# A change to a kernel

A Trainium2 kernel in raw Bass. Each change is traced through the code before it is run; then its result is given, and at the end why.

## The inputs

From the reference program:

~~~python
D_MODEL = 1024
BATCH = 1
SEQ = 256
DEPTH = 1
DEC_BATCH = 1
DEC_SEQ = 1024
PAST_LEN = 512
GRID_W = 64
HEAD_DIM = 64
ATTN_SCALE = HEAD_DIM ** -0.5
EPS = 1e-6
NA_HEADS = 8
NA_WIDTH = NA_HEADS * HEAD_DIM
NA_KH = 8
NA_KW = 16
NA_QCB = 16
NA_KCB = 32
NA_NCB = GRID_W // NA_QCB
WA_Q_HEADS = 8
WA_KV_HEADS = 2
WA_GROUP = WA_Q_HEADS // WA_KV_HEADS
WA_WIDTH = WA_Q_HEADS * HEAD_DIM
WA_KV_WIDTH = WA_KV_HEADS * HEAD_DIM
WINDOW = 128
WA_BLOCK = 128
ROPE_HALF = HEAD_DIM // 2
ROPE_BASE = 10000.0
IN_SPLITS = (NA_WIDTH, NA_WIDTH, NA_WIDTH, NA_WIDTH,
             WA_WIDTH, WA_KV_WIDTH, WA_KV_WIDTH, WA_WIDTH,
             D_MODEL, D_MODEL)
D_IN = 4 * NA_WIDTH + 2 * WA_WIDTH + 2 * WA_KV_WIDTH + 2 * D_MODEL
kernel_name = "hybrid_natten_swa_diffusion_step"
_drawn_inputs = setup_inputs
def setup_inputs(seed: int = 0) -> dict:
    key = jax.random.key(seed)
    ks = jax.random.split(key, 20)
    f32 = jnp.float32
    nrm = lambda k, shp, s: jax.random.normal(k, shp, f32) * s
    return {
        "x_prompt": nrm(ks[0], (BATCH, SEQ, D_MODEL), 1.0),
        "x_sample": nrm(ks[1], (DEC_BATCH, DEC_SEQ, D_MODEL), 1.0),
        "cache_a_k": nrm(ks[2], (DEC_BATCH, DEPTH, PAST_LEN, NA_HEADS, HEAD_DIM), 1.0),
        "cache_a_v": nrm(ks[3], (DEC_BATCH, DEPTH, PAST_LEN, NA_HEADS, HEAD_DIM), 1.0),
        "cache_b_k": nrm(ks[4], (DEC_BATCH, DEPTH, PAST_LEN, WA_KV_HEADS, HEAD_DIM), 1.0),
        "cache_b_v": nrm(ks[5], (DEC_BATCH, DEPTH, PAST_LEN, WA_KV_HEADS, HEAD_DIM), 1.0),
        "c": nrm(ks[6], (DEC_BATCH, D_MODEL), 1.0),
        "c_ctx": nrm(ks[7], (D_MODEL,), 1.0),
        "w_ada": nrm(ks[8], (DEPTH, D_MODEL, 3 * D_MODEL), D_MODEL ** -0.5),
        "b_ada": nrm(ks[9], (DEPTH, 3 * D_MODEL), 0.02),
        "w_in": nrm(ks[10], (DEPTH, D_MODEL, D_IN), D_MODEL ** -0.5),
        "rpb_a": nrm(ks[11], (DEPTH, NA_HEADS, 2 * NA_KH - 1, 2 * NA_KW - 1), 0.1),
        "sink_b": nrm(ks[12], (DEPTH, WA_Q_HEADS), 0.5),
        "w_br_a": nrm(ks[13], (DEPTH, NA_WIDTH, D_MODEL), NA_WIDTH ** -0.5),
        "w_br_b": nrm(ks[14], (DEPTH, WA_WIDTH, D_MODEL), WA_WIDTH ** -0.5),
        "w_out": nrm(ks[15], (DEPTH, D_MODEL, D_MODEL), D_MODEL ** -0.5),
        "final_norm_g": 1.0 + nrm(ks[16], (D_MODEL,), 0.02),
    }
def setup_inputs(seed=0):
    import zlib
    import numpy as np
    out = dict(_drawn_inputs(seed))
    spreads = {}
    factors = {'cache_a_k': 3.364,
     'cache_a_v': 3.015,
     'cache_b_k': 3.808,
     'cache_b_v': 3.406,
     'rpb_a': 64.0,
     'sink_b': 28.856,
     'final_norm_g': 8.197}
    for name, (base, spread) in spreads.items():
        noise = np.random.default_rng([zlib.crc32(name.encode()), seed]).standard_normal(out[name].shape)
        drawn = base * np.exp(spread * noise) if base else spread * noise
        out[name] = __import__('jax').numpy.asarray(drawn.astype(out[name].dtype))
    for name, factor in factors.items():
        out[name] = (out[name] * factor).astype(out[name].dtype)
    return out
~~~

## The kernel

This version passes the check below. Parts that the changes do not touch are left out, as marked.

~~~python
from contextlib import ExitStack
import numpy as np
import concourse.bass as bass
from concourse import mybir
F32 = mybir.dt.float32
F32R = mybir.dt.float32r
ALU = mybir.AluOpType
ACT = mybir.ActivationFunctionType
AX = mybir.AxisListType
P = 128
D = 1024
KD = D // P
LAT, PROMPT = 1024, 256
TOK = LAT + PROMPT
# ... lines 15 to 17 left out
ROWS = LAT // GRID_W
NA_HEADS, NA_KH, NA_KW = 8, 8, 16
CB = 8
CW = GRID_W // CB
# ... lines 22 to 28 left out
EPS = 1e-6
QSCALE = -(HD ** -0.5)
# ... lines 31 to 38 left out
NU = len(UNITS)
ENDS = [3, 6, 10]
# ... lines 41 to 45 left out
def split_mm(eng, out, lhs, rhs, n_k):
    for k in range(n_k):
        for i, (a, b) in enumerate(((0, 0), (0, 1), (1, 0))):
            mm = eng.matmul(out, lhs(a, k), rhs(b, k), start=(k == 0 and i == 0), stop=(k == n_k - 1 and i == 2))
    return mm
def front(nc, io, block, left, right, right_later, ident, scol, hm, wv, wkb, wt, wraw, craw, w_in, w_hi, w_lo):
    def sem(name):
        return nc.alloc_semaphore(name=name)
    ccol, bcol, modf, ss, rms, rstd, epsc = left["ccol"], left["bcol"], left["modf"], left["ss"], left["rms"], left["rstd"], left["epsc"]
# ... lines 55 to 68 left out
    HW = VH * HD // 2
# ... lines 70 to 78 left out
    ENDS = [7, 6]
# ... lines 80 to 83 left out
        sem(n) for n in ("silu_done", "scl_done", "mod_hi", "mod_lo", "ada_used", "mod_mm", "mod_row", "mod_col", "mod_ready"))
    sq_done, rms_done, rstd_done, xn_done, xt_done = (
        sem(n) for n in ("sq_done", "rms_done", "rstd_done", "xn_done", "xt_done"))
    h_done, hi_done, lo_done, wv_hi, wv_lo, wk_hi, wk_lo = (
        sem(n) for n in ("h_done", "hi_done", "lo_done", "wv_hi", "wv_lo", "wk_hi", "wk_lo"))
    k_mm, k_raw, k_swp, k_cos, k_sin, k_rot, k_hi, k_lo, k_copy = (
        sem(n) for n in ("k_mm", "k_raw", "k_swp", "k_cos", "k_sin", "k_rot", "k_hi", "k_lo", "k_copy"))
    mm_done, v_hi, v_lo, v_copy, out_done = (sem(n) for n in ("v_mm", "v_hi", "v_lo", "v_copy", "out_done"))
    v_out = [sem(f"v_out{i}") for i in range(4)]
    wg_in = [sem(f"wg_in{i}") for i in range(2)]
    g_acc, g_mm, g_row = (sem(n) for n in ("g_acc", "g_mm", "g_row"))
# ... lines 95 to 120 left out
    def _(sp):
# ... lines 122 to 125 left out
        def load_ada(half, k):
# ... lines 127 to 129 left out
            sp.dma_start(ring(n), io["w_ada"][k * P:(k + 1) * P, half * D:(half + 1) * D]).then_inc(ring_in[n % RING], 16)
# ... lines 131 to 139 left out
        def load_gate(kg):
            if kg >= 2:
                sp.wait_ge(g_acc, 2 * (kg - 1))
            sp.dma_start(wgate(kg)[:, :], io["w_ada"][kg * P:(kg + 1) * P, 2 * D:3 * D]).then_inc(wg_in[kg % 2], 16)
# ... lines 144 to 174 left out
        sp.wait_ge(sq_done, XG[0][1])
# ... lines 176 to 214 left out
    def _(pool):
        pool.memset(scol[:, :, 2:4], 0.0).then_inc(const_set, 1)
        pool.memset(epsc[:, :], EPS).then_inc(const_set, 1)
# ... lines 218 to 222 left out
    def _(pe):
        def modulation(half, k):
            n = (SHIFT, SCALE)[half] + k
            end = k == ENDS[half]
            if (half, k) in SPLIT:
                j = SPLIT.index((half, k))
                pe.wait_ge(mod_lo, j + 1)
                for c in range(2):
                    for part in range(2):
                        mm = pe.matmul(v_ps[0:4, 2 * half + c, :], scl[:, k, :], mod_part(j, part)[:, c * 512:(c + 1) * 512],
                                       start=False, stop=(end and part == 1))
                    if end:
                        mm.then_inc(mod_mm, 1)
            else:
                ring_wait(pe, n)
                for c in range(2):
                    mm = pe.matmul(v_ps[0:4, 2 * half + c, :], scol[:, k, :], ring(n)[:, c * 512:(c + 1) * 512],
                                   start=(k == 0), stop=False)
            if not end:
                mm.then_inc(ada_used, 1)
        def columns(half):
            if half == 1:
                pe.wait_ge(mod_ready, 2)
            for b in range(KD):
# ... lines 247 to 249 left out
                mm = pe.transpose(mod_ps[:, 4 * blk:4 * blk + 4], modrow[:, b // 4, (b % 4) * P:(b % 4 + 1) * P],
                                  ident[0:4, 0:4])
            mm.then_inc(mod_col, 1)
        def transposed(i):
# ... lines 254 to 257 left out
            for t in range(XG[g][1]):
                mm = pe.transpose(t_ps[:, i % 2, t * P:(t + 1) * P], x(g)[:, t, k * P:(k + 1) * P], ident[:, :])
            mm.then_inc(xt_done, 1)
        def keys_chunk(g, k):
            t0, n = tokens(g)
            pe.wait_ge(lo_done, g * KD + k + 1)
            for i, (a, b) in enumerate(((0, 0), (0, 1), (1, 0))):
                mm = pe.matmul(k_ps[:, 0:n], wkb[:, a, k * P:(k + 1) * P], hm[:, b, k, t0:t0 + n],
                               start=(k == 0 and i == 0), stop=(k == KD - 1 and i == 2))
            if k == KD - 1:
                mm.then_inc(k_mm, 1)
        def value_unit(u):
            t, n = UNITS_V[u]
            pe.wait_ge(lo_done, KD * (1 if t < 4 else 2 if t < 8 else 3))
            if u == 0:
                for m, (k0, nk) in enumerate(VK):
                    pe.wait_ge(wv_lo, m + 1)
                    for k in range(k0, k0 + nk):
                        for i, (a, b) in enumerate(((0, 0), (0, 1), (1, 0))):
                            mm = pe.matmul(v_ps[:, 0, 0:HW], hm[:, a, k, 0:P], wv[:, b, k, 0:HW],
                                           start=(k == 0 and i == 0), stop=(k == KD - 1 and i == 2))
                mm.then_inc(mm_done, 1)
# ... lines 280 to 286 left out
        def gate_sum():
# ... lines 288 to 290 left out
            for c in range(2):
                for s in range(2):
                    mm = pe.matmul(t_ps[0:2, c, :], pick[:, 2 * s:2 * s + 2], gacc[:, s, c * 512:(c + 1) * 512],
                                   start=(s == 0), stop=(s == 1))
            mm.then_inc(g_mm, 1)
# ... lines 296 to 337 left out
    def _(act):
        def square(g, t):
# ... lines 340 to 342 left out
            if n > 0 and g > 0:
                act.wait_ge(sq_done, n)
            act.activation(x1[:, t, :] if g == 0 else junk[:, :], x(g)[:, t, :], ACT.Square, accum_out=ss[:, n:n + 1]).then_inc(sq_done, 1)
        def root(g):
            t0, n = XG[g]
            act.wait_ge(sq_done, t0 + n)
            act.activation(rms[:, t0:t0 + n], ss[:, t0:t0 + n], ACT.Sqrt, bias=epsc[:, 0:1], scale=1.0 / D
                           ).then_inc(rms_done, 1)
        def values_high(m):
            ring_wait(act, VALUES + m)
            act.activation(values_split(m, 0), values_raw(m), ACT.Copy).then_inc(wv_hi, 1)
        def modulate(i):
# ... lines 355 to 359 left out
            act.activation(h32[:, i % 2, 0:n], t_ps[:, i % 2, 0:n], ACT.Identity,
                           bias=modf[:, k, stream:stream + 1], scale=modf[:, KD + k, stream:stream + 1]
                           ).then_inc(h_done, 1)
        def keys(g):
# ... lines 364 to 371 left out
            act.activation((rot if g == 2 else raw)[:, 0:n], k_ps[:, 0:n], ACT.Copy).then_inc(k_raw, 1)
        def value(u):
# ... lines 374 to 377 left out
            if t >= 8:
                act.activation(vout[:, t - 8, n * HW:(n + 1) * HW], v_ps[:, u % 4, 0:HW], ACT.Copy).then_inc(v_copy, 1)
# ... lines 380 to 388 left out
        def mod_high(j):
            half, k = SPLIT[j]
            ring_wait(act, (SHIFT, SCALE)[half] + k)
            act.activation(mod_part(j, 0), ring((SHIFT, SCALE)[half] + k), ACT.Copy).then_inc(mod_hi, 1)
# ... lines 393 to 404 left out
        act.activation(wkb[:, 0, :], ring(KEYS), ACT.Copy).then_inc(wk_hi, 1)
# ... lines 406 to 408 left out
        act.activation(modrow[:, 0, :], v_ps[0:4, 2, :], ACT.Copy).then_inc(mod_row, 1)
# ... lines 410 to 441 left out
    def _(dve):
        def normalise(g):
            t0, n = XG[g]
            dve.wait_ge(rms_done, g + 1)
            dve.reciprocal(rstd[:, t0:t0 + n], rms[:, t0:t0 + n]).then_inc(rstd_done, 1)
# ... lines 447 to 469 left out
        def keys(g):
            t0, n = tokens(g)
            dve.wait_ge(k_raw, g + 1)
            if g < 2:
                dve.wait_ge(table_in, 32)
                dve.tensor_tensor(rot[:, :], raw[:, :], cos[:, t0:t0 + n], ALU.mult).then_inc(k_cos, 1)
                dve.stream_shuffle(swp[:, :], raw[:, :], SWAP16).then_inc(k_swp, 1)
                dve.wait_ge(k_swp, g + 1)
                dve.tensor_tensor(swp[:, :], swp[:, :], sin[:, t0:t0 + n], ALU.mult).then_inc(k_sin, 1)
                dve.wait_ge(k_sin, g + 1)
                dve.wait_ge(k_cos, g + 1)
                dve.tensor_tensor(rot[:, :], rot[:, :], swp[:, :], ALU.add).then_inc(k_rot, 1)
# ... lines 482 to 501 left out
        def gate_product(kg):
            dve.wait_ge(wg_in[kg % 2], 16 * (kg // 2 + 1))
            for s in range(2):
# ... lines 505 to 508 left out
                else:
                    dve.wait_ge(g_acc, 2 * (kg - 1) + s + 1)
                    dve.scalar_tensor_tensor(out=gacc[:, s, :], in0=wgate(kg)[:, :], scalar=scol[:, kg, s:s + 1],
                                             in1=gacc[:, s, :], op0=ALU.mult, op1=ALU.add).then_inc(g_acc, 1)
        mods = mod_ps[:, 0:8 * KD].rearrange("p (b s) -> p b s", s=4)
        bias = bcol[:, :].rearrange("p (b o) -> p b o", o=1)
# ... lines 515 to 524 left out
        for t in range(2, XG[0][1]):
            dve.tensor_tensor_reduce(x1[:, t, :], x0[:, t, :], x0[:, t, :], 1.0, 0.0, ALU.mult, ALU.add, ss[:, t:t + 1]
                                     ).then_inc(sq_done, 1)
# ... lines 528 to 538 left out
        dve.tensor_tensor(modf[:, 0:KD, :], modf[:, 0:KD, :], mods[:, 0:KD, 2:4], ALU.add).then_inc(mod_ready, 1)
# ... lines 540 to 548 left out
        dve.tensor_tensor(modf[:, KD:, :], modf[:, KD:, :], mods[:, KD:, 2:4], ALU.add).then_inc(mod_ready, 1)
# ... lines 550 to 577 left out
        for c in range(2):
            dve.tensor_tensor(grow[:, c * 512:(c + 1) * 512], t_ps[0:2, c, :], brow[c], ALU.add).then_inc(g_row, 1)
# ... lines 580 to 582 left out
def pairs(nc, io, block, hm, ident, wt, wraw, craw, w_in, w_hi, w_lo, tiles, own, counts, earlier_stage, branch, f=None):
    A = branch == "a"
    def sem(name):
        return nc.alloc_semaphore(name=f"{name}_{branch}")
# ... lines 587 to 609 left out
    NG = PROJ * 3
# ... lines 611 to 625 left out
    proj_done, xa, xd, x_used = sem("proj_done"), sem("xa"), sem("xd"), sem("x_used")
    vw_in, m1_done, o_out = sem("vw_in"), sem("m1_done"), sem("o_out")
    if A:
        comb_in = [sem("comb_in0"), sem("comb_in1")]
        ko_done, ko_out, q2_zero = (sem(n) for n in ("ko_done", "ko_out", "q2_zero"))
        stored, v_lo = earlier_stage
    else:
        const_in, band_in, kk_in, m3_done, esk_done, den_done = (
            sem(n) for n in ("const_in", "band_in", "kk_in", "m3_done", "esk_done", "den_done"))
        r_raw, r_swp, r_cos, r_sin, r_rot, nsk_done = (
            sem(n) for n in ("r_raw", "r_swp", "r_cos", "r_sin", "r_rot", "nsk_done"))
# ... lines 637 to 662 left out
        both = s_ps[:, 2 * t:2 * t + 2, :].rearrange("p a b -> p (a b)")
# ... lines 664 to 693 left out
    def _(sp):
# ... lines 695 to 700 left out
        def body(p, last):
# ... lines 702 to 720 left out
            def load_bias(h):
                sp.wait_ge(m_done, pb * 2 * STEPS)
                sp.dma_start(comb[:, h, :], io["bias"][2 * p + h]).then_inc(comb_in[h], 16)
# ... lines 724 to 773 left out
    def _(pe):
        def body(p, last):
            pb = p + base
            pe.wait_ge(exp_done, pb * 2 * STEPS)
            def project(n):
# ... lines 779 to 785 left out
                mm = split_mm(pe, s_ps[:, bank, 0:tn], lambda a, k: tile(i, a, k),
                              lambda b, k: hm[:, b, k, t0:t0 + tn], KD)
                mm.then_inc(proj_done, 1)
            def unit(u):
# ... lines 790 to 796 left out
                mm = split_mm(pe, d_ps[:, 0:n], lambda a, k: tile(i, a, k), lambda b, k: hm[:, b, k, t0:t0 + n], KD)
                mm.then_inc(d_done, 1)
            def score(s, t, out, rhs, head=None):
# ... lines 800 to 805 left out
                cols = lambda ap: ap[..., q0:q0 + P]
                pe.matmul(out, cols(q1[:, h, :]), rhs(h, slice(0, P)), start=True, stop=False)
                return pe.matmul(out, cols(q2[:, h, :]), rhs(h, slice(0, P)), start=False, stop=True)
            def scores(s):
# ... lines 810 to 824 left out
                for t in range(2):
                    if s == 0:
                        for head in range(2):
                            mm = score(s, t, prompt_scores(t, head), lambda h, r: kk[r, h, LAT:TOK], head)
# ... lines 829 to 831 left out
                    mm = score(s, t, near_bank(s, t), lambda h, r: kk[r, h, near])
                mm.then_inc(s_done, 1)
            def transposes(s, c):
# ... lines 835 to 839 left out
                for b, (kb, t) in enumerate(chunk_blocks(s)[c]):
                    mm = pe.transpose(t_ps[:, n % 2, b * P:(b + 1) * P], probs_block(s, t, kb), ident[:, :])
                mm.then_inc(t_done, 1)
            def weighted(s, half):
# ... lines 844 to 864 left out
                for n, (v, b0, c0, nb) in enumerate(work):
                    for part in range(2):
                        mm = pe.matmul(o_ps[:, c0 * P:(c0 + nb) * P], v, pt[:, part, b0 * P:(b0 + nb) * P],
# ... lines 868 to 871 left out
                mm.then_inc(pvb_done if half else pva_done, 1)
# ... lines 873 to 897 left out
    def _(act):
# ... lines 899 to 903 left out
        def body(p, last):
            pb = p + base
            def split_keys():
                act.wait_ge(craw_in, (loads(p) + 1) * 32)
                for h in range(2):
                    r0 = HD * h
                    act.activation(kc[r0:r0 + HD, h, :], craw[r0:r0 + HD, 0:PAST], ACT.Copy,
                                   scale=QSCALE if A else 1.0).then_inc(ckh, 1)
            def split_values():
                act.activation(vc[:, :, :, 0:HD],
                               craw[:, PAST:PAST + 4 * CH * HD].rearrange("p (b h c) -> p b h c", h=CH, c=HD),
                               ACT.Copy).then_inc(cvh, 1)
            def projected(n):
# ... lines 917 to 920 left out
                if A and n < 3:
                    sign = -1.0 if g == 2 else 1.0
                    act.activation(by_column(q1[0:HD, 0, :], g), rows(bank[0:HD, :], g), ACT.Copy, scale=sign).then_inc(xa, 1)
                    act.wait_ge(xd, p * 9 + 2 * n + 1)
                    act.activation(by_column(q1[0:HD, 1, :], g), rows(bank[HD:P, :], g), ACT.Copy, scale=sign).then_inc(xa, 1)
                elif A:
                    act.activation(by_column(kk[0:HD, 0, :], g), rows(bank[0:HD, :], g), ACT.Copy).then_inc(xa, 1)
                else:
# ... lines 929 to 932 left out
                    act.activation((rot if g == 2 else raw)[:, 0:tn], bank, ACT.Copy, scale=QSCALE).then_inc(r_raw, 1)
# ... lines 934 to 942 left out
            def high(s, chunks):
                for c in chunks:
                    n = chunk0[s] + c
                    cols = len(chunk_blocks(s)[c]) * P
# ... lines 947 to 953 left out
            def exps(s):
                for t in range(2):
                    n = pb * 2 * STEPS + 2 * s + t + 1
                    act.wait_ge(m_done, n)
                    if t == 0:
                        act.wait_ge(t_done, chunk_base(p) + (chunk0[s - 1] + min(2, chunks[s - 1]) if s > 0 else 0))
                        act.wait_ge(r_done, pb * STEPS + s)
                    if s == 0:
                        for h in range(2):
                            c = 2 * t + h
                            ex = act.activation(prompt_probs(t, h), prompt_scores(t, h), ACT.Exp, bias=mx[:, c:c + 1],
                                                scale=-1.0, accum_out=den[:, c:c + 1])
                            if h == 1:
                                ex.then_inc(exp_done, 1)
                            if not A:
                                es = act.activation(esk[:, c:c + 1], nsk[:, h:h + 1], ACT.Exp, bias=mx[:, c:c + 1],
                                                    scale=-1.0)
# ... lines 971 to 973 left out
                    act.activation(probs_run(s, t), scores_run(s, t), ACT.Exp, bias=mx[:, t:t + 1], scale=-1.0,
                                   accum_out=den[:, t:t + 1]).then_inc(exp_done, 1)
# ... lines 976 to 982 left out
            def gate(u):
# ... lines 984 to 988 left out
                act.activation(gst[:, u % 2, 0:n], d_ps[:, 0:n], ACT.Copy).then_inc(g_done, 1)
            def tile_high(n):
                i = SPLITS[n][0] if not (last and n == 3) else 2
                act.wait_ge(w_in, (p * TILES + BEFORE + n + 1) * 16)
                if A:
                    sem, value = [(proj_done, p * NG + 3), (proj_done, p * NG + 6), (d_done, pb * NU + ENDS[0]),
                                  (d_done, pb * NU + ENDS[1]), (d_done, pb * NU + ENDS[2])][n]
                else:
                    sem, value = [(d_done, pb * NU), (proj_done, p * NG + 3), (d_done, pb * NU + ENDS[0]),
                                  (d_done, pb * NU + ENDS[1 if last else 2])][n]
                act.wait_ge(sem, value)
# ... lines 1000 to 1005 left out
            def low_half(s):
# ... lines 1007 to 1011 left out
                cols = 4 * P if s == 0 else 2 * P
                if A and s == 0:
                    act.wait_ge(ko_out, (p + 1) * 16)
                act.activation(otmp[0:HD, 0:cols], o_ps[HD:P, 0:cols], ACT.Copy).then_inc(ot_done, 1)
# ... lines 1016 to 1070 left out
    def _(dve):
# ... lines 1072 to 1074 left out
        else:
            dve.wait_ge(sink_in, 16)
            dve.tensor_scalar(nsink[:, :], sink[:, :], -1.0, None, ALU.mult).then_inc(nsk_done, 1)
            dve.wait_ge(nsk_done, 1)
        def body(p, last):
# ... lines 1080 to 1082 left out
            def split_keys():
                for h in range(2):
                    r0, r1 = HD * h, HD * (1 - h)
                    dve.wait_ge(ckh, loads(p) * 2 + h + 1)
                    dve.scalar_tensor_tensor(out=kc[r1:r1 + HD, h, :], in0=craw[r0:r0 + HD, 0:PAST],
                                             scalar=QSCALE if A else 1.0, in1=kc[r0:r0 + HD, h, :].bitcast(F32),
                                             op0=ALU.mult, op1=ALU.subtract).then_inc(c_split, 1)
# ... lines 1090 to 1094 left out
            def projected(n):
# ... lines 1096 to 1100 left out
                if A and n < 3 and g == 2:
                    dve.tensor_scalar(q1[HD:P, 1, tok], bank[HD:P, :], -1.0, None, ALU.mult).then_inc(xd, 1)
                    dve.wait_ge(xa, p * 9 + 2 * n + 1)
                    dve.tensor_scalar(q1[HD:P, 0, tok], bank[0:HD, :], -1.0, None, ALU.mult).then_inc(xd, 1)
# ... lines 1105 to 1123 left out
                elif A:
# ... lines 1125 to 1127 left out
                    if g == 2:
                        dve.wait_ge(ko_out, p * 16)
                        dve.tensor_scalar(kout[:, :], bank, 1.0 / KEY_SCALE, None, ALU.mult).then_inc(ko_done, 1)
# ... lines 1131 to 1135 left out
                else:
                    dve.wait_ge(r_raw, p * 3 + n + 1)
                    if g < 2:
                        dve.wait_ge(const_in, 32)
                        dve.wait_ge(x_used, p * NG + n)
                        dve.tensor_tensor(rot[:, :], raw[:, :], cos[:, tok], ALU.mult).then_inc(r_cos, 1)
                        dve.stream_shuffle(swp[:, :], raw[:, :], SWAP16).then_inc(r_swp, 1)
                        dve.wait_ge(r_swp, p * 2 + g + 1)
                        dve.tensor_tensor(swp[:, :], swp[:, :], sin[:, tok], ALU.mult).then_inc(r_sin, 1)
                        dve.wait_ge(r_sin, p * 2 + g + 1)
                        dve.wait_ge(r_cos, p * 2 + g + 1)
                        dve.tensor_tensor(rot[:, :], rot[:, :], swp[:, :], ALU.add).then_inc(r_rot, 1)
# ... lines 1148 to 1156 left out
            def low(s, chunks):
                for c in chunks:
                    n = chunk0[s] + c
                    cols = len(chunk_blocks(s)[c]) * P
                    dve.wait_ge(hi_done, chunk_base(p) + n + 1)
                    dve.tensor_tensor(pt[:, 1, c * 512:c * 512 + cols], t_ps[:, n % 2, 0:cols],
                                      pt[:, 0, c * 512:c * 512 + cols].bitcast(F32), ALU.subtract).then_inc(lo_done, 1)
# ... lines 1164 to 1203 left out
            def normalise(s):
# ... lines 1205 to 1208 left out
                if A:
                    dve.reciprocal(rden[:, 0:n], den[:, 0:n]).then_inc(r_done, 1)
                else:
                    dve.wait_ge(esk_done, p * 2 * STEPS + 2 * s + 2)
                    dve.tensor_tensor(den2[:, 0:n], den[:, 0:n], esk[:, 0:n], ALU.add).then_inc(den_done, 1)
                    dve.wait_ge(den_done, p * STEPS + s + 1)
                    dve.reciprocal(rden[:, 0:n], den2[:, 0:n]).then_inc(r_done, 1)
                dve.wait_ge(r_done, pb * STEPS + s + 1)
# ... lines 1217 to 1240 left out
            def add_halves(s):
# ... lines 1242 to 1251 left out
                elif A:
                    h, j = (s - 1) // 4, (s - 1) % 4
                    dst = grid(ost[HD * h:HD * h + HD, :], 0, ROWS, 2 * CW * j, 2 * CW).rearrange("p r (t c) -> p t r c", t=2)
                    dve.tensor_tensor(dst, o_ps[0:HD, 0:2 * P].rearrange("p (t r c) -> p t r c", t=2, c=CW),
                                      otmp[0:HD, 0:2 * P].rearrange("p (t r c) -> p t r c", t=2, c=CW), ALU.add
                                      ).then_inc(o_done, 1)
                else:
                    for t in range(2):
                        last = dve.tensor_tensor(ost[HD * t:HD * t + HD, (s - 1) * P:s * P],
                                                 o_ps[0:HD, t * P:(t + 1) * P], otmp[0:HD, t * P:(t + 1) * P], ALU.add)
# ... lines 1262 to 1300 left out
CT = 256
PIECES = 4
GSLOTS = 4
CHUNKS_ = TOK // CT
WT = 2 * KD
def weight(f, m, part):
    return f["wb"][m][:, part, :] if m < KD else f["wo"][m - KD][:, part, :]
# ... lines 1308 to 1312 left out
def tile_high_f(act, f, m):
    act.wait_ge(f["w_in"][(m - 2) % 4], ((m - 2) // 4 + 1) * 16)
    act.activation(weight(f, m, 0), weight_raw(f, m), ACT.Copy).then_inc(f["w_hi"], 1)
# ... lines 1316 to 1319 left out
def load_first(sp, f, io, n):
    for which, d in enumerate(("gates_d", "o_d")):
        sp.dma_start(f["oz0"][:, n, which, :, :], io[d][2 * n:2 * n + 2, :, 0:CT].rearrange("b p t -> p b t")
# ... lines 1323 to 1326 left out
def first_gated(dve, f, n):
    oz0, og = f["oz0"], f["og"]
    dve.wait_ge(f["silu_done"], n + 1)
    dve.tensor_tensor(oz0[:, n, 1, :, :], oz0[:, n, 1, :, :], oz0[:, n, 0, :, :], ALU.mult).then_inc(f["og_prod"], 1)
# ... lines 1331 to 1335 left out
def finish_tables(nc, own):
    def sem(name):
        return nc.alloc_semaphore(name=f"{name}_f")
    f = dict(own)
    f["w_in"] = [sem(f"w_in{s}") for s in range(4)]
    f["first_in"] = [sem(f"first_in{n}") for n in range(PIECES)]
    for n in ("w_hi", "w_lo", "silu_done", "og_prod", "og_hi", "og_lo"):
        f[n] = sem(n)
    return f
def finish(nc, io, block, f, counts, w_lo, o_out_a, ko_out, o_out, x_used):
    def sem(name):
        return nc.alloc_semaphore(name=f"{name}_f")
    og, oz, oz0, gt, tp, mg, x, y, gate, gain = (
        f[n] for n in ("og", "oz", "oz0", "gt", "tp", "mg", "x", "y", "gate", "gain"))
    ss, rms, rstd, epsc = (f[n] for n in ("ss", "rms", "rstd", "epsc"))
    b_ps, y_ps, wb, wo = f["b_ps"], f["y_ps"], f["wb"], f["wo"]
# ... lines 1352 to 1355 left out
    g_out = [counts["g_out0"], counts["g_out1"]]
    oz_in = f["first_in"][0:2]
    gt_in = [sem(f"gt_in{s}") for s in range(GSLOTS)]
    sig_done, b_prod, summed, mg_hi, mg_lo = (sem(n) for n in ("sig", "b_prod", "summed", "mg_hi", "mg_lo"))
    b_done = [sem("b_done0"), sem("b_done1")]
    x_in, y_out = [sem("x_in0"), sem("x_in1")], [sem("y_out0"), sem("y_out1")]
    gate_in, gain_in, eps_set = sem("gate_in"), sem("gain_in"), sem("eps_set")
    y_mm, gated, res, sq_done, rms_done, r_done, y_done = (
        sem(n) for n in ("y_mm", "gated", "res", "sq", "rms", "r", "y"))
# ... lines 1365 to 1370 stand in the diff
            body(i, False, False)
        body(CHUNKS_ - 1, False, True)
    @block.sync
    def _(sp):
        def load_w(m):
            if m >= 6:
                wait_split(sp, f, m - 4)
            src = io["w_br"][m] if m < KD else io["w_out"][:, m - KD, :]
            sp.dma_start(weight_raw(f, m), src).then_inc(w_in[(m - 2) % 4], 16)
        def load_oz(i, n):
            tok = bass.ds(i * CT, CT)
# ... lines 1382 to 1384 left out
            for which in range(2):
                sp.dma_start(oz[:, n % 2, which, :, :], srcs[which]).then_inc(oz_in[n % 2], 16)
        def load_gt(i, j):
            src = io["gates_d"][8:24, :, bass.ds(i * CT, CT)].rearrange("(w j) p t -> j p w t", w=2)[j]
# ... lines 1389 to 1411 left out
        def body(i, first, last):
# ... lines 1413 to 1417 left out
            if first:
                load_w(WT - 1)
                sp.dma_start(gain[:, :], io["gain"].to_broadcast([P, D])).then_inc(gain_in, 16)
# ... lines 1421 to 1423 left out
            for e in range(2):
                src = io["x"][bass.ds(i * CT + e * P, P), :]
                if first:
                    wait_split(sp, f, WT - 2 + e)
                else:
                    sp.wait_ge(sq_done, i * 2 + e - 1)
                sp.dma_start(x[:, e, :], src).then_inc(x_in[e], 16)
            stream = io["gate_d"][bass.ds(i // (LAT // CT), 1), :].to_broadcast([P, D])
            if not first:
                sp.wait_ge(gated, i * 4)
            sp.dma_start(gate[:, :], stream).then_inc(gate_in, 16)
            if not last:
                load_oz(i + 1, 2)
                load_oz(i + 1, 3)
                for j in range(GSLOTS):
                    load_gt(i + 1, j)
# ... lines 1440 to 1450 stand in the diff
            act.wait_ge(oz_in[n % 2], ((i - 1) * (PIECES // 2) + n // 2 + 2) * 32)
            act.activation(oz[:, n % 2, 1, :, :], oz[:, n % 2, 1, :, :], ACT.Silu).then_inc(silu_done, 1)
        def sigmoid(i, j):
            g = gt[(j + 2) % GSLOTS]
            act.wait_ge(gt_in[j % GSLOTS], (i * (KD // GSLOTS) + j // GSLOTS + 1) * 16)
            act.activation(g[:, :, :], g[:, :, :], ACT.Sigmoid).then_inc(sig_done, 1)
        def root(i, e):
            act.wait_ge(res, i * 4 + 2 * e + 2)
            act.activation(x[:, e, :], y[:, e, :], ACT.Square, accum_out=ss[:, e:e + 1]).then_inc(sq_done, 1)
            act.wait_ge(sq_done, i * 2 + e + 1)
            act.activation(rms[:, e:e + 1], ss[:, e:e + 1], ACT.Sqrt, bias=epsc[:, 0:1], scale=1.0 / D
                           ).then_inc(rms_done, 1)
        act.wait_ge(eps_set, 1)
        def body(i, first, last):
            sigmoid(i, 0)
            sigmoid(i, 1)
            if not first:
                for e in range(2):
                    root(i - 1, e)
            for j in range(KD):
                if 0 < j < KD - 1:
                    sigmoid(i, j + 1)
                if first:
                    for m in EXTRA[j]:
                        tile_high_f(act, f, m)
                act.wait_ge(summed, i * KD + j + 1)
                act.activation(mg[:, 0, j, :], tp[:, j % 2, 0, :], ACT.Copy).then_inc(mg_hi, 1)
            if not last:
# ... lines 1479 to 1486 stand in the diff
        def og_low(i, n):
            pool.wait_ge(og_hi, i * PIECES + n + 1)
            pool.tensor_tensor(og[:, n, 1, :, :], oz[:, n % 2, 0, :, :], og[:, n, 0, :, :].bitcast(F32), ALU.subtract
                               ).then_inc(og_lo, 1)
        pool.memset(epsc[:, 0:1], EPS).then_inc(eps_set, 1)
        def body(i, first, last):
            for j in range(KD):
                pool.wait_ge(b_prod, (i * KD + j) * 2 + 2)
                pool.tensor_tensor(tp[:, j % 2, 0, :], tp[:, j % 2, 0, :], tp[:, j % 2, 1, :], ALU.add
                                   ).then_inc(summed, 1)
                pool.wait_ge(mg_hi, i * KD + j + 1)
                pool.tensor_tensor(mg[:, 1, j, :], tp[:, j % 2, 0, :], mg[:, 0, j, :].bitcast(F32), ALU.subtract
# ... lines 1499 to 1504 left out
    def _(pe):
        pe.wait_ge(exp_done, ALL * 2 * STEPS)
        def body(i, first, last):
            def branch(j, br):
# ... lines 1509 to 1516 left out
                split_mm(pe, b_ps[:, j % 2, br, 0:CT],
                         lambda a, k: wb[j][:, a, (4 * br + k) * P:(4 * br + k + 1) * P],
                         lambda b, k: og[:, 2 * br + k // 2, b, k % 2, :], 4).then_inc(b_done[br], 1)
            for j0 in range(0, KD, 2):
                if first and j0 == 0:
                    for br in range(2):
                        branch(0, br)
                        branch(1, br)
                    continue
                for j in range(j0, j0 + 2):
                    for br in range(2):
                        branch(j, br)
            if first:
# ... lines 1530 to 1539 stand in the diff
            for e in range(2):
                if first:
                    for k in range(KD):
                        pe.wait_ge(mg_lo, i * KD + k + 1)
                        wait_split(pe, f, KD + k)
                        for n in range(2):
                            output(e, n, k)
# ... lines 1547 to 1552 stand in the diff
                        output(e, n, k)
        turns(pe, body)
    @block.vector
    def _(dve):
        def gate_o(i, n):
            dve.wait_ge(silu_done, i * PIECES + n + 1)
            dve.tensor_tensor(oz[:, n % 2, 0, :, :], oz[:, n % 2, 0, :, :], oz[:, n % 2, 1, :, :], ALU.mult
                              ).then_inc(og_prod, 1)
            dve.wait_ge(og_prod, i * PIECES + n + 1)
            if n == 0:
                dve.wait_ge(b_done[1], i * KD)
            dve.tensor_copy(og[:, n, 0, :, :], oz[:, n % 2, 0, :, :]).then_inc(og_hi, 1)
        def scaled(i, e):
            dve.wait_ge(rms_done, i * 2 + e + 1)
            dve.reciprocal(rstd[:, e:e + 1], rms[:, e:e + 1]).then_inc(r_done, 1)
# ... lines 1568 to 1573 stand in the diff
                dve.wait_ge(sig_done, i * KD + j + 1)
                if not (first and j < 2):
                    dve.wait_ge(mg_lo, i * KD + j - 1)
                for br in range(2):
                    dve.wait_ge(b_done[br], i * KD + j + 1)
                    dve.tensor_tensor(tp[:, j % 2, br, :], b_ps[:, j % 2, br, 0:CT], gt[(j + 2) % GSLOTS][:, br, :], ALU.mult
                                      ).then_inc(b_prod, 1)
                if j == 1 and not first:
                    for e in range(2):
                        scaled(i - 1, e)
                if first:
                    for m in EXTRA[j]:
                        tile_low_f(dve, f, m)
            if not last:
                for n in range(PIECES):
                    gate_o(i + 1, n)
            if first:
                dve.wait_ge(gain_in, 16)
            dve.wait_ge(gate_in, (i + 1) * 16)
            for e in range(2):
# ... lines 1594 to 1599 stand in the diff
                    dve.tensor_tensor(y[:, e, half], y_ps[:, e, half], gate[:, half], ALU.mult).then_inc(gated, 1)
                    dve.wait_ge(gated, i * 4 + 2 * e + n + 1)
                    dve.tensor_tensor(y[:, e, half], y[:, e, half], x[:, e, half], ALU.add).then_inc(res, 1)
                if last:
                    scaled(i, e)
        turns(dve, body)
COUNTS = ("craw_in", "c_split", "ckh", "cvh", "s_done", "m_done", "exp_done", "r_done", "p_done", "t_done",
          "hi_done", "lo_done", "pva_done", "pvb_done", "ot_done", "o_done", "d_done", "g_done")
TILES_TOTAL = 3 + 5 * PAIRS + 4 * PAIRS
GAP0, GAP1, GAP2 = 896, 512, 344
def build(nc, io):
    w_in, w_hi, w_lo = (nc.alloc_semaphore(name=n) for n in ("w_in", "w_hi", "w_lo"))
# ... lines 1612 to 1615 left out
    with ExitStack() as ctx:
        hm = sb(ctx, "h", [P, 2, KD, TOK], F32R)
        ident = sb(ctx, "ident_sb", [P, P])
        with ExitStack() as first:
            small = {n: sb(first, n, shape, side="right") for n, shape in (
                ("ccol", [P, KD, 2]), ("scol", [P, KD, 4]), ("bcol", [P, 2 * KD]), ("modf", [P, 2 * KD, 2]),
                ("ss", [P, 12]), ("rms", [P, 12]), ("rstd", [P, 12]), ("epsc", [P, 1]), ("pick", [P, 4]))}
            small["scl"] = sb(first, "scl", [P, KD, 4], F32R, "right")
            small["junk"] = sb(first, "junk", [P, D], mybir.dt.bfloat16, "right")
            wv = sb(first, "wv", [P, 2, KD, VH * HD], F32R, "right")
            wkb = sb(first, "wkb", [P, 2, D], F32R, "right")
            with ExitStack() as begin:
                left = dict(small, x1=sb(begin, "x1", [P, 4, D]), x2=sb(begin, "x2", [P, 2, D]),
                            h32=sb(begin, "h32", [P, 2, 512]))
                right = dict(wada=sb(begin, "wada", [P, 6, D], side="right"), x0=sb(begin, "x0", [P, 4, D], side="right"))
            wt = sb(ctx, "wt", [P, 3, 2, D], F32R)
            wraw = sb(ctx, "wraw", [P, D])
            craw = sb(ctx, "craw", [P, D])
            later = {n: sb(first, n, shape, dt, "right") for n, shape, dt in (
                ("cos", [P, LAT], F32), ("sin", [P, LAT], F32), ("raw", [P, 512], F32), ("swp", [P, 512], F32),
                ("rot", [P, 512], F32), ("kst", [P, 2, TOK], F32R), ("vst", [P, 4, VH // 2, 2 * HD], F32R),
                ("vout", [P, 2, VH * HD], F32), ("kout", [P, PROMPT], F32), ("gw", [P, D], F32))}
# ... lines 1638 to 1660 left out
    with ExitStack() as ctx:
        wb = [wt[:, 0, :, :], wt[:, 1, :, :]] + [sb(ctx, f"wb{j}", [P, 2, D], F32R) for j in range(2, KD)]
        wo = [sb(ctx, f"wo{k}", [P, 2, D], F32R) for k in range(4)]
        sb(ctx, "kept", [P, P + 4 * D])
        wo.append(sb(ctx, "wo4", [P, 2, D], F32R))
        own_f = {"y": sb(ctx, "y_f", [P, 2, D])}
        wo += [sb(ctx, f"wo{k}", [P, 2, D], F32R) for k in range(5, KD)]
        own_f.update({n: sb(ctx, n + "_f", shape) for n, shape in (
            ("x", [P, 2, D]), ("gate", [P, D]), ("gain", [P, D]), ("kept", [P, GAP2]))})
        own_f["mg"] = sb(ctx, "mg", [P, 2, KD, CT], F32R)
        own_f["tp"] = sb(ctx, "tp", [P, 2, 2, CT])
        own_f["oz"] = sb(ctx, "oz", [P, 2, 2, 2, CT])
        own_f["gt"] = [sb(ctx, f"gt{n}", [P, 2, CT]) for n in range(GSLOTS)]
        with ExitStack() as early:
            own_f["oz0"] = sb(early, "oz0", [P, PIECES, 2, 2, CT])
        own_f["og"] = sb(ctx, "og", [P, PIECES, 2, 2, CT], F32R)
        own_f["b_ps"] = ps(ctx, "b_ps", [P, 2, 2, 512])
        own_f["y_ps"] = ps(ctx, "y_ps", [P, 2, D])
        x = own_f["x"]
        own_f.update(wb=wb, wo=wo, stage=[x[:, 0, :], x[:, 1, :], wraw[:, :], craw[:, :]])
        own_f.update({n: tiles["norm_f"][:, 2 * i:2 * i + 2] for i, n in enumerate(("ss", "rms", "rstd", "epsc"))})
# ... lines 1682 to 1717 left out
def layout(x_prompt, x_sample, cache_a_k, cache_a_v, cache_b_k, cache_b_v, c, c_ctx, w_ada, b_ada, w_in, rpb_a,
# ... lines 1719 to 1730 left out
    cols = f(w_in)[0].reshape(KD, P, -1).transpose(1, 0, 2)
# ... lines 1732 to 1755 left out
    io = {}
# ... lines 1757 to 1759 left out
        io[name] = nc.dram_tensor(name, shape, F32, kind="Internal").ap()
    for name, shape in OUTS.items():
        io[name] = nc.dram_tensor(name, shape, F32, kind="ExternalOutput").ap()
# ... lines 1763 to 1769 left out
~~~

## The check

Each version is built for the chip and then run in the instruction-level simulator with its race detector on. The run must end, and the outputs must be finite and agree with the reference within bounds. A version can fail by a data race, a semaphore race, a deadlock, NaN or inf, wrong values, a read of memory that it has not written, or a refusal by the build. The simulator fills memory that was never written with NaN and refuses most reads of bytes that still belong to an earlier tile.

## Change 1, to the kernel above

~~~diff
--- before.py
+++ after.py
@@ -1365,6 +1365,11 @@
     ALL = 2 * PAIRS
     HALF = NU // 2
     EXTRA = [[4], [5, 6], [7], [8, 9], [10], [11, 12], [13], [14, 15]]
+    TAIL = [slice(0, 512), slice(512, 768), slice(768, 1024)]
+    tail_ss = [ss[:, 0:1], ss[:, 1:2], epsc[:, 1:2]]
+    tail_sum = rms[:, 0:1]
+    tail_junk = oz[:, 0, 0, :, :].rearrange("p a b -> p (a b)")
+    t_sum, t_gain, t_out = sem("t_sum"), sem("t_gain"), sem("t_out")
     def turns(eng, body):
         body(0, True, False)
         with eng.Fori(1, CHUNKS_ - 1) as i:
@@ -1440,11 +1445,14 @@
             for e in range(2):
                 dst = io["y"][bass.ds(i * CT + e * P, P), :]
                 sp.wait_ge(y_done, i * 2 + e + 1)
-                sp.dma_start(dst, y[:, e, :]).then_inc(y_out[e], 16)
+                if last and e == 1:
+                    sp.dma_start(dst[:, 0:512], y[:, e, 0:512]).then_inc(y_out[e], 16)
+                else:
+                    sp.dma_start(dst, y[:, e, :]).then_inc(y_out[e], 16)
         turns(sp, body)
         sp.wait_ge(ko_out, PAIRS * 16)
         sp.wait_ge(y_out[0], CHUNKS_ * 16)
-        sp.wait_ge(y_out[1], CHUNKS_ * 16)
+        sp.wait_ge(y_out[1], (CHUNKS_ + 1) * 16)
     @block.scalar
     def _(act):
         def silu(i, n):
@@ -1479,8 +1487,21 @@
                 for n in range(PIECES):
                     silu(i + 1, n)
             if last:
-                for e in range(2):
-                    root(i, e)
+                root(i, 0)
+                for q, cols in enumerate(TAIL):
+                    act.wait_ge(res, i * 4 + 2 + q + 1)
+                    if q > 0:
+                        act.wait_ge(sq_done, i * 2 + q + 1)
+                    act.activation(tail_junk[:, 0:cols.stop - cols.start], y[:, 1, cols], ACT.Square, accum_out=tail_ss[q]
+                                   ).then_inc(sq_done, 1)
+                act.wait_ge(t_sum, 3)
+                act.wait_ge(sq_done, i * 2 + 4)
+                act.activation(rms[:, 1:2], tail_ss[2], ACT.Sqrt, bias=tail_sum, scale=1.0 / D).then_inc(rms_done, 1)
+                act.wait_ge(t_gain, 3)
+                act.wait_ge(r_done, i * 2 + 2)
+                act.activation(y[:, 1, 512:], x[:, 1, 512:], ACT.Copy, scale=rstd[:, 1:2]).then_inc(t_out, 1)
+                act.wait_ge(t_out, 1)
+                act.dma_start(io["y"][i * CT + P:i * CT + 2 * P, 512:], y[:, 1, 512:]).then_inc(y_out[1], 16)
         turns(act, body)
     @block.gpsimd
     def _(pool):
@@ -1530,10 +1551,10 @@
                 pe.wait_ge(lo_done, CHUNKS_ALL)
                 pe.wait_ge(o_done, ALL * STEPS)
                 pe.wait_ge(g_done, ALL * NU)
-            def output(e, n, k):
+            def output(e, n, k, cols=None):
+                cols = cols or slice(n * 512, (n + 1) * 512)
                 for q, (a, b) in enumerate(((0, 0), (0, 1), (1, 0))):
-                    mm = pe.matmul(y_ps[:, e, n * 512:(n + 1) * 512], mg[:, a, k, e * P:(e + 1) * P],
-                                   wo[k][:, b, n * 512:(n + 1) * 512],
+                    mm = pe.matmul(y_ps[:, e, cols], mg[:, a, k, e * P:(e + 1) * P], wo[k][:, b, cols],
                                    start=(k == 0 and q == 0), stop=(k == KD - 1 and q == 2))
                 if k == KD - 1:
                     mm.then_inc(y_mm, 1)
@@ -1547,6 +1568,11 @@
                     continue
                 for n in range(2):
                     pe.wait_ge(gated, i * 4 + 2 * e + n - 3)
+                    if last and e == 1 and n == 1:
+                        for cols in TAIL[1:]:
+                            for k in range(KD):
+                                output(e, n, k, cols)
+                        continue
                     for k in range(KD):
                         if e == 0 and n == 0:
                             pe.wait_ge(mg_lo, i * KD + k + 1)
@@ -1568,6 +1594,26 @@
             dve.wait_ge(r_done, i * 2 + e + 1)
             dve.scalar_tensor_tensor(out=y[:, e, :], in0=y[:, e, :], scalar=rstd[:, e:e + 1], in1=gain[:, :],
                                      op0=ALU.mult, op1=ALU.mult).then_inc(y_done, 1)
+        def tail(i):
+            for q, cols in enumerate(TAIL):
+                dve.wait_ge(y_mm, i * 4 + 2 + q + 1)
+                dve.tensor_tensor(y[:, 1, cols], y_ps[:, 1, cols], gate[:, cols], ALU.mult).then_inc(gated, 1)
+                dve.wait_ge(gated, i * 4 + 2 + q + 1)
+                dve.tensor_tensor(y[:, 1, cols], y[:, 1, cols], x[:, 1, cols], ALU.add).then_inc(res, 1)
+                dve.wait_ge(res, i * 4 + 2 + q + 1)
+                dve.tensor_tensor(x[:, 1, cols], y[:, 1, cols], gain[:, cols], ALU.mult).then_inc(t_gain, 1)
+                if q == 1:
+                    dve.wait_ge(sq_done, i * 2 + 3)
+                    dve.tensor_tensor(tail_sum, tail_ss[0], tail_ss[1], ALU.add).then_inc(t_sum, 1)
+                    dve.wait_ge(t_sum, 1)
+                    dve.tensor_scalar(tail_sum, tail_sum, 1.0 / D, None, ALU.mult).then_inc(t_sum, 1)
+                    dve.wait_ge(t_sum, 2)
+                    dve.tensor_scalar(tail_sum, tail_sum, EPS, None, ALU.add).then_inc(t_sum, 1)
+            dve.wait_ge(rms_done, i * 2 + 2)
+            dve.reciprocal(rstd[:, 1:2], rms[:, 1:2]).then_inc(r_done, 1)
+            dve.wait_ge(r_done, i * 2 + 2)
+            dve.wait_ge(t_gain, 3)
+            dve.tensor_scalar(y[:, 1, 0:512], x[:, 1, 0:512], rstd[:, 1:2], None, ALU.mult).then_inc(y_done, 1)
         tile_low_f(dve, f, 3)
         def body(i, first, last):
             for j in range(KD):
@@ -1594,6 +1640,9 @@
                 dve.wait_ge(x_in[e], (i + 1) * 16)
                 if not first:
                     dve.wait_ge(y_out[e], i * 16)
+                if last and e == 1:
+                    tail(i)
+                    continue
                 for n in range(2):
                     half = slice(n * 512, (n + 1) * 512)
                     dve.wait_ge(y_mm, i * 4 + 2 * e + n + 1)
~~~

### Trace

1. Hunks in order.
 - Setup: names `TAIL` (column ranges 0:512, 512:768, 768:1024), `tail_ss`, `tail_sum` (`rms[:, 0:1]`), `tail_junk` (part of `oz`), and semaphores `t_sum`, `t_gain`, `t_out`.
 - SP: the last store for e=1 covers only columns 0:512; the final wait on `y_out[1]` rises to `(CHUNKS_ + 1) * 16`.
 - ACT: in the last chunk, `root(i, 1)` becomes three squares, one Sqrt, a scaling Copy of the upper half, and a DMA.
 - PE: `output` takes `cols`; the last e=1, n=1 half becomes two groups in `y_ps[:, 1, 512:768]` and `y_ps[:, 1, 768:1024]`.
 - DVE: `tail(i)` replaces the e=1 work of the last chunk.

2. Sizes. TOK is 1280 and CT is 256, so `CHUNKS_` is 5 and the last i is 4. `epsc` is a two-column slice of `norm_f`, so `epsc[:, 1:2]` exists; it is written by the third square's `accum_out` before Sqrt reads it. Only `epsc[:, 0:1]` holds EPS and that column stays untouched. `oz[:, 0, 0, :, :]` flattens to 512 columns, enough for the widest square. No new SBUF or PSUM allocation appears.

3. Counts on `y_mm`, `gated` and `res`. Four chunks give 16 each. At i=4, e=0 takes them to 18. The tail waits for `i * 4 + 2 + q + 1` = 19, 20, 21. PE increments `y_mm` once for n=0 (19), once for columns 512:768 (20) and once for 768:1024 (21). ACT waits for `res` 19, 20, 21. These agree.

4. `sq_done`. Four chunks give 8, `root(4, 0)` gives 9, and the three squares give 10, 11, 12. ACT waits 10 before q=1 and 11 before q=2, then 12 before Sqrt. DVE waits `i * 2 + 3` = 11 before adding `tail_ss[0]` and `tail_ss[1]`, which is exactly the second square. Agreed.

5. Could DVE and ACT block each other? DVE at q=1 has raised `res` to 20 before waiting for `sq_done` 11, and ACT needs only that for square 1. `t_sum` then goes 1, 2, 3, with DVE waiting between dependent operations. DVE at q=2 needs `y_mm` 21, from PE, whose wait `gated >= i * 4 + 2 * e + n - 3` is 16 at e=1, n=1. Then Sqrt raises `rms_done` to 10, DVE waits 10, the reciprocal raises `r_done` to 10, and ACT waits 10. No cycle.

6. Does `tail_sum` overwrite a live `rms[:, 0:1]`? `scaled(i, 0)` runs on DVE before the tail and waits for `r_done` 9 after its reciprocal has read that column, so the overwrite comes later. `ss[:, 0:1]` is rewritten by square 0 after the Sqrt of `root(4, 0)`, on the same strict FIFO engine. Is that read complete by then? Square 0 waits for `res` 19, and DVE produces that only after `scaled(4, 0)` waited for `rms_done` 9. The order is closed by that wait.

7. The arithmetic: `tail_sum` becomes (s0+s1)/D + EPS, and Sqrt computes sqrt(s2/D + `tail_sum`), the right rms. `x[:, 1, cols]` becomes y times gain. ACT multiplies the upper half and DVE the lower half by `rstd[:, 1:2]`. Values match the old formula up to rounding.

8. SBUF hazards. DVE rewrites `x[:, 1, cols]` after the `res` wait, so the add that reads x has finished. ACT rewrites `y[:, 1, 512:]` after `t_gain` 3, and its own squares are complete by `sq_done` 12. DVE rewrites `y[:, 1, 0:512]` after `rms_done` 10, which follows square 0. `tail_junk` overwrites `oz` slot 0, last read by DVE's `gate_o` and Pool's `og_low` for this chunk; the products over `og` require both results through the PE wait, whose lines are left out in `branch`. No later load of `oz` is issued when `last` holds.

9. DMA counts on `y_out[1]`. Chunks 0 to 3 give 64, the SP half 80, the ACT half 96, and the final wait is 96. The only earlier waiter, DVE's `dve.wait_ge(y_out[e], i * 16)`, asks 64 at i=4, before either half can be issued since both depend on the tail. So a partial mixture of the two increments meets no wait. ACT waits for `t_out` 1 before its DMA; the two destinations are disjoint columns.

10. PSUM banks. `y_ps` is `[P, 2, D]` fp32: 8 KiB per partition, four banks. `y_ps[:, 1, 512:1024]` is exactly the last 2 KiB of it, one bank, given that 512-column outputs in the passing code must each fit a bank. Both `TAIL[1]` and `TAIL[2]` therefore lie in that one bank, all 128 partitions, so all four quadrants.

11. Does the second group's `start=True` harm the first? It clears the written bits, not data, and the first group is already stopped. Its 256 columns keep their sums, so values survive. The hazard left is timing between engines.

12. What orders the DVE read of columns 512:768 with the PE writes of 768:1024? PE issues
`for cols in TAIL[1:]: for k in range(KD): output(e, n, k, cols)`
with no wait inside. After the 24th matmul of the first group `y_mm` becomes 20. PE goes straight to 24 matmuls of 256 columns into the same bank. DVE holds at `dve.wait_ge(y_mm, i * 4 + 2 + q + 1)` = 20 for q=1, then runs `tensor_tensor(y[:, 1, cols], y_ps[:, 1, cols], ...)`, reading that bank. A PE wait on `gated` 20 before the second group would separate them, and none exists; DVE does not wait for 21 before q=1.
 The PSUM page of the Trainium skill says that a TensorE write and a VectorE read in one bank and quadrant at once raise a collision even at disjoint columns, and that the guard must be by bank, not address. The two groups here are guarded only by address.

13. Is the overlap real? DVE's q=0 work, three elementwise operations over 512 columns, can run while PE computes the first 24 matmuls, so DVE is likely parked at 20. Even if DVE is late, nothing orders the read against the second group. The old form had one `y_mm` increment after the whole bank was complete, and the next write waited on `gated`.

14. Remaining places: operand rules look legal. ACT takes pointer bias `tail_sum` and pointer scale `rstd`, each tensor operation has one PSUM input, and Pool gets none. Start partitions are all 0.

15. Weighing. Counts, values and SBUF ordering close. The open fault is the unordered pair in the last bank of `y_ps`: PE writing columns 768:1024 while DVE reads 512:768. It comes before any output could be compared, and the forecast is that the race check reports a PSUM bank conflict in the last chunk.

Verdict before the run: it fails with a data race (chance of passing: 8 in 100).

### Result

The version failed with a data race.

~~~text
PsumBankConflict: PSUM bank conflict (core 0): DVE READ(y_ps) and the earlier PE WRITE(y_ps) both use PSUM bank 7, partitions 0-31, and nothing orders them: the earlier instruction is PE instruction #7407 and engine DVE is only synchronized with PE instructions through #7388.
Prior Instruction I-13940 :  PE Matmult out=[dt.float32@y_ps_set+1792:[[2048, 128], [1, 256]]] in=[dt.float32r@wo6_set+768:[[2048, 128], [1, 256]], dt.float32r@mg_set+1664:[[4096, 128], [1, 128]]] start_tensor_calc=False stop_tensor_calc=False tile_size=(128, 128) tile_position=(0, 0) 
Current Instruction I-14294 : DVE TensorTensor wait:S[y_mm_f]>=20 out=[dt.float32@y_f_set+1536:[[2048, 128], [1, 256]]] in=[dt.float32@y_ps_set+1536:[[2048, 128], [1, 256]], dt.float32@gate_f_set+512:[[1024, 128], [1, 256]]] op=AluOpType.mult  update:S[gated_f]++1
~~~

## Trying a fix

Steps 10 and 12 found this fault. The PE write at `y_ps_set+1792` is `TAIL[2]`; the DVE read at `y_ps_set+1536` is `TAIL[1]`, released by `y_mm_f` 20. Both use bank 7. The last group needs another, released bank to keep both groups overlapping DVE work.

~~~diff
--- before.py
+++ after.py
@@ -1369,4 +1369,5 @@
     tail_ss = [ss[:, 0:1], ss[:, 1:2], epsc[:, 1:2]]
     tail_sum = rms[:, 0:1]
+    tail_ps = [y_ps[:, 1, 0:512], y_ps[:, 1, 512:768], y_ps[:, 0, 0:256]]
     tail_junk = oz[:, 0, 0, :, :].rearrange("p a b -> p (a b)")
     t_sum, t_gain, t_out = sem("t_sum"), sem("t_gain"), sem("t_out")
@@ -1552,8 +1553,8 @@
                 pe.wait_ge(o_done, ALL * STEPS)
                 pe.wait_ge(g_done, ALL * NU)
-            def output(e, n, k, cols=None):
+            def output(e, n, k, cols=None, out=None):
                 cols = cols or slice(n * 512, (n + 1) * 512)
                 for q, (a, b) in enumerate(((0, 0), (0, 1), (1, 0))):
-                    mm = pe.matmul(y_ps[:, e, cols], mg[:, a, k, e * P:(e + 1) * P], wo[k][:, b, cols],
+                    mm = pe.matmul(y_ps[:, e, cols] if out is None else out, mg[:, a, k, e * P:(e + 1) * P], wo[k][:, b, cols],
                                    start=(k == 0 and q == 0), stop=(k == KD - 1 and q == 2))
                 if k == KD - 1:
@@ -1570,7 +1571,9 @@
                     pe.wait_ge(gated, i * 4 + 2 * e + n - 3)
                     if last and e == 1 and n == 1:
-                        for cols in TAIL[1:]:
+                        for q in range(1, 3):
+                            if q == 2:
+                                pe.wait_ge(gated, i * 4 + 1)
                             for k in range(KD):
-                                output(e, n, k, cols)
+                                output(e, n, k, TAIL[q], tail_ps[q])
                         continue
                     for k in range(KD):
@@ -1598,5 +1601,5 @@
             for q, cols in enumerate(TAIL):
                 dve.wait_ge(y_mm, i * 4 + 2 + q + 1)
-                dve.tensor_tensor(y[:, 1, cols], y_ps[:, 1, cols], gate[:, cols], ALU.mult).then_inc(gated, 1)
+                dve.tensor_tensor(y[:, 1, cols], tail_ps[q], gate[:, cols], ALU.mult).then_inc(gated, 1)
                 dve.wait_ge(gated, i * 4 + 2 + q + 1)
                 dve.tensor_tensor(y[:, 1, cols], y[:, 1, cols], x[:, 1, cols], ALU.add).then_inc(res, 1)
~~~

The third group now writes bank 4, through `y_ps[:, 0, 0:256]`, while DVE may read bank 7. `gated` 17 shows that the e=0, n=0 product has left bank 4, and it depends only on `y_mm` 17, so no cycle forms. DVE reads the new place after `y_mm` 21. Counts and allocations stay the same. The main remaining risk is a second fault in the left-out lines around `oz` or the norm columns, which the early stop would have hidden. Chance of passing: 86 in 100.

The patched version passed the check.

The patched version's pass confirms the repair for the check; it was not run on a chip. It cures the fault: DVE can still read columns 512:768 while PE works on the third group. That group gives up only a start before `gated` 17. The forecast's "it depends only on `y_mm` 17" is false: DVE also waits on `gate_in`, `x_in[0]` and `y_out[0]`, none of which waits for that group.

## Why change 1 failed

The rule that decides the case is that two engines must be ordered per PSUM bank and quadrant, disjoint columns included. It comes from the PSUM page of the Trainium skill, and the run's check applies it.

Before the change, PE raised `y_mm` only after all 512 columns of a half, a whole bank, were written. DVE read afterwards, and a later write to that bank waited on `gated`.

A chip would be harmed when the accesses overlap: the page measured `PSUM_COLLISION` and wrong read data (this kernel not run on one).

The trace in hindsight. Step 12, resting on the bank sum in step 10, decided it. Recounted: 8 k times 3 products gives 24 matmuls per group; DVE's tail waits on `y_mm` are 19, 20, 21; PE's `gated` wait at e=1, n=1 is 16; `sq_done` ends at 12, `rms_done` and `r_done` at 10, `y_out[1]` at 96. Step 14's "each tensor operation has one PSUM input" is false: in `tail` only the three multiplications by `gate` read PSUM. None has more than one such input, so the operands are legal. Step 8 leaned on left-out lines in `branch` for the reuse of `oz` by `tail_junk`. The patched version keeps that reuse, the `t_sum` chain and the split store, so the check accepts all three in it; on a chip they are not run.

To carry over. When a matmul output is split into column groups so that another engine can start early, check whether the groups share a PSUM bank and quadrant and, if they do, whether anything orders the reader of the first group with the writes of the next.
